# A change to a kernel

A Trainium2 kernel in Tile for eight cores. Each change is traced through the code before it is run; then its result is given, and at the end why.

## The inputs

From the reference program:

~~~python
D_MODEL = 1024
BATCH = 1
SEQ = 1024
DEPTH = 1
MEM_LEN = 256
C_CONV = D_MODEL
CONV_WIDTH = 31
SB_HEADS = 16
SB_HEAD_DIM = D_MODEL // SB_HEADS
D_ATT = SB_HEADS * SB_HEAD_DIM
N_BRANCHES = 2
D_IN = 2 * C_CONV + 3 * D_ATT + N_BRANCHES * D_MODEL
Q_BLOCK = 128
XA_HEADS = 4
XA_HEAD_DIM = D_MODEL // XA_HEADS
PEER_HEADS = 8
PEER_KEYS = 128
PEER_EXPERTS = PEER_KEYS * PEER_KEYS
PEER_QDIM = 256
PEER_HALF = PEER_QDIM // 2
PEER_TOPK = 16
TOK_BLOCK = 128
EPS = 1e-6
kernel_name = "hybrid_conv_stickbreak_peer_block"
_drawn_inputs = setup_float32
def setup_float32(seed: int = 0) -> dict:
    key = jax.random.key(0)
    ks = jax.random.split(key, 26)
    def nrm(k, shape, scale):
        return jax.random.normal(k, shape, jnp.float32) * scale
    def gain(k, shape):
        return 1.0 + 0.01 * jax.random.normal(k, shape, jnp.float32)
    L = DEPTH
    return {
        "x": nrm(ks[0], (BATCH, SEQ, D_MODEL), 1.0),
        "mem": nrm(ks[1], (BATCH, MEM_LEN, D_MODEL), 1.0),
        "norm_mix_g": gain(ks[2], (L, D_MODEL)),
        "w_in": nrm(ks[3], (L, D_MODEL, D_IN), D_MODEL ** -0.5),
        "b_gate": nrm(ks[4], (L, N_BRANCHES * D_MODEL), 0.1),
        "conv_dw_w": nrm(ks[5], (L, CONV_WIDTH, C_CONV), CONV_WIDTH ** -0.5),
        "conv_dw_b": nrm(ks[6], (L, C_CONV), 0.02),
        "conv_ln_g": gain(ks[7], (L, C_CONV)),
        "conv_ln_b": nrm(ks[8], (L, C_CONV), 0.02),
        "w_conv_out": nrm(ks[9], (L, C_CONV, D_MODEL), C_CONV ** -0.5),
        "w_attn_out": nrm(ks[10], (L, D_ATT, D_MODEL), D_ATT ** -0.5),
        "w_out": nrm(ks[11], (L, D_MODEL, D_MODEL), D_MODEL ** -0.5),
        "norm_xattn_g": gain(ks[12], (L, D_MODEL)),
        "norm_mem_g": gain(ks[13], (L, D_MODEL)),
        "w_xq": nrm(ks[14], (L, D_MODEL, D_MODEL), D_MODEL ** -0.5),
        "w_xkv": nrm(ks[15], (L, D_MODEL, 2 * D_MODEL), D_MODEL ** -0.5),
        "w_xo": nrm(ks[16], (L, D_MODEL, D_MODEL), D_MODEL ** -0.5),
        "norm_ffn_g": gain(ks[17], (L, D_MODEL)),
        "w_peer_q": nrm(ks[18], (L, D_MODEL, PEER_HEADS * PEER_QDIM), D_MODEL ** -0.5),
        "peer_sub_keys": nrm(ks[19], (L, 2, PEER_KEYS, PEER_HALF), PEER_HALF ** -0.5),
        "peer_u": nrm(ks[20], (L, PEER_EXPERTS, D_MODEL), D_MODEL ** -0.5),
        "peer_v": nrm(ks[21], (L, PEER_EXPERTS, D_MODEL), PEER_HEADS ** -0.5),
        "norm_final_g": gain(ks[22], (D_MODEL,)),
    }
def setup_float32(seed=0):
    import zlib
    import numpy as np
    out = dict(_drawn_inputs(seed))
    spreads = {}
    factors = {'norm_mix_g': 4.025,
     'conv_ln_g': 5.307,
     'conv_ln_b': 3.843,
     'norm_xattn_g': 8.0,
     'norm_mem_g': 8.0,
     'norm_ffn_g': 26.352,
     'norm_final_g': 31.792}
    for name, (base, spread) in spreads.items():
        noise = np.random.default_rng([zlib.crc32(name.encode()), seed]).standard_normal(out[name].shape)
        drawn = base * np.exp(spread * noise) if base else spread * noise
        out[name] = __import__('jax').numpy.asarray(drawn.astype(out[name].dtype))
    for name, factor in factors.items():
        out[name] = (out[name] * factor).astype(out[name].dtype)
    return out
def setup_inputs():
    return {k: jnp.asarray(v).astype(jnp.bfloat16) for k, v in setup_float32(0).items()}
~~~

## The kernel

This version passes the check below. Parts that the changes do not touch are left out, as marked.

~~~python
import random
import concourse.bass as bass
from concourse import mybir
from concourse.masks import make_identity
DT = mybir.dt
F32, BF, HF = DT.float32, DT.bfloat16, DT.float16
AL = mybir.AluOpType
AF = mybir.ActivationFunctionType
AX = mybir.AxisListType
RG = [list(range(8))]
CORES = ("core_a", "core_b", "hbm")
EPS = 1e-6
_DBG = None
def input_shard_spec():
    return {
        "conv_dw_w": (None, None, CORES),
        "conv_dw_b": (None, CORES),
        "peer_u": (None, CORES, None),
        "peer_v": (None, CORES, None),
    }
NPE, NPO = 13, 6
LIFE = {
    "xn": (16384, 0, 0), "xh": (16384, 0, 4), "xl": (16384, 0, 2),
    "wq": (2048, 0, 1), "wk": (2048, 0, 1), "wv": (2048, 0, 2),
    "wa": (2048, 0, 1), "wg": (2048, 0, 1), "wc": (2048, 0, 4), "wt": (2048, 0, 4),
    "rbc": (4096, 0, 4), "diag": (NPE * 256, 0, 3),
    "memn": (4096, 2, 6), "wxk": (2048, 2, 6), "wxv": (2048, 2, 6),
    "m0": (4096, 5, 5), "m1": (4096, 5, 5), "mh": (4096, 5, 6), "ml": (4096, 5, 6), "kv32": (2048, 5, 6), "rmb": (1024, 5, 6),
    "kvs": (2048, 5, 9), "kvall": (16384, 6, 9),
    "t0": (4096, 1, 2), "t1": (4096, 1, 2), "t2": (4096, 1, 2),
    "qh": (2048, 1, 4), "ql": (2048, 1, 4), "kh": (2048, 1, 4), "kl": (2048, 1, 4),
    "vh": (2048, 1, 4), "vl": (2048, 1, 4),
    "b0": (4096, 2, 4), "b1": (4096, 2, 4), "c0": (4128, 2, 4), "c1": (4128, 2, 4),
    "w0": (2048, 2, 4), "w1": (2048, 2, 4), "w2": (2048, 2, 4), "w3": (2048, 2, 4),
    "T0": (2048, 2, 4), "T1": (2048, 2, 4),
    "snd2": (12288, 2, 5), "u": (2112, 1, 3), "u32": (4224, 1, 3), "ya": (4096, 1, 3), "yb": (4096, 1, 3), "yc0": (4096, 1, 3), "yc1": (4096, 1, 3),
    "snd1": (4096, 2, 4), "rcv1": (4096, 4, 5), "rcv2": (12288, 5, 8),
    "Wc": (16384, 1, 5), "Wa": (16384, 3, 5), "Wo": (16384, 3, 8),
    "Wxq": (16384, 6, 9), "Wxo": (16384, 7, 10),
    "jk": (2048, 0, 0), "xo": (2048, 0, 1), "xT": (2048, 1, 8),
    "un4": (2048, 4, 11), "un5": (2048, 4, 11), "un0": (2048, 4, 11), "un1": (2048, 4, 11), "un2": (2048, 4, 11), "un3": (2048, 4, 11),
    "uT": (32768, 5, 13),
    "k0": (4096, 4, 11), "k1": (4096, 4, 11), "k2": (4096, 4, 11), "k3": (4096, 5, 11),
    "ah": (2048, 4, 11), "al": (2048, 4, 11), "bh": (2048, 5, 11), "bl": (2048, 5, 11),
    "x1": (4096, 8, 10), "p": (2048, 9, 10), "pT": (2048, 9, 10),
    "x2": (4096, 10, 18), "h3": (2048, 10, 11), "h3all": (16384, 10, 13),
    "wpo": (4096, 1, 5), "wpT": (4096, 4, 6), "Wps": (4096, 5, 9), "Wpa": (32768, 9, 17),
    "sc": (8192, 11, 12),
    "ge0": (16384, 12, 15), "ge1": (16384, 12, 17),
    "Gs0": (16384, 13, 14), "Gs1": (16384, 13, 14), "Gr0": (16384, 13, 15), "Gr1": (16384, 14, 15),
    "s00": (8192, 15, 16), "r00": (8192, 15, 16), "s10": (4096, 16, 17), "r10": (4096, 16, 17),
    "s20": (2048, 17, 18), "r20": (2048, 17, 18), "s21": (2048, 17, 18), "r21": (2048, 17, 18),
    "cand": (8192, 12, 12), "eq1": (4096, 12, 12), "eq2": (4096, 12, 12),
    "sel": (768, 12, 13), "selT": (1536, 13, 13),
    "oA0": (4096, 13, 13), "oA1": (4096, 13, 13), "oB0": (4096, 13, 13), "oB1": (4096, 13, 13),
    "x30": (2048, 16, 17), "xg0": (2048, 16, 17), "sq0": (1024, 16, 17), "xb0": (1024, 16, 17), "os0": (2048, 16, 17),
    "x31": (1024, 17, 18), "xg1": (1024, 17, 18), "sq1": (512, 17, 18), "xb1": (512, 17, 18), "os1": (2048, 17, 18),
    "x32": (1024, 18, 18), "xg2": (1024, 18, 18), "sq2": (512, 18, 18), "os2": (2048, 18, 18),
    "oa0": (16384, 16, 18), "oa1": (16384, 17, 18), "oa2": (16384, 18, 18),
}
def _pack(order, limit):
    pos = {}
    for n in order:
        sz, s, e = LIFE[n]
        sz = (sz + 31) // 32 * 32
        busy = sorted((pos[m], pos[m] + (LIFE[m][0] + 31) // 32 * 32) for m in pos
                      if not (LIFE[m][2] < s or LIFE[m][1] > e))
        o = 0
        for a, b in busy:
            if o + sz <= a:
                break
            o = max(o, b)
        pos[n] = o
        if o + sz > limit:
            return None
    return pos
def _place(limit):
    rnd = random.Random(1)
    for i in range(4000):
        mag = 0.0 if i == 0 else 0.6
        order = sorted(LIFE, key=lambda n: (-LIFE[n][0] * (1 + (LIFE[n][2] - LIFE[n][1]) / 64) * (1 + mag * rnd.random()),
                                            LIFE[n][1], n))
        pos = _pack(order, limit)
        if pos and pos["Wxq"] == pos["Wc"]:
            return pos
    raise AssertionError("SBUF plan does not fit")
def kernel(tc, ins, outs):
    nc = tc.nc
    V, S, G, PE, SY = nc.vector, nc.scalar, nc.gpsimd, nc.tensor, nc.sync
    pid = nc.partition_id()
    pos = _place(192 * 1024)
    def dump(name, ap):
        if _DBG is not None:
            _DBG(tc, name, ap)
    with tc.sbuf_pool(name="cst", bufs=1) as cp, tc.sbuf_pool(name="main", bufs=1) as mp:
        open_, pool = [], {}
        def phase(n):
            while open_:
                open_.pop().__exit__(None, None, None)
            for nm, bufs in ((("sm", 8),) if n == 2 else (("big", 3), ("sm", 2))):
                open_.append(tc.psum_pool(name="%s%d" % (nm, n), bufs=bufs))
                pool[nm] = open_[-1].__enter__()
        phase(1)
        def T(n, shape, dt):
            return mp.tile(shape, dt, name=n + "_t", tag=n, offset=pos[n])
        def big(dt=F32, w=1024):
            return pool["big"].tile([128, w], dt, name="big", tag="big")
        def sm(dt=F32, w=512):
            return pool["sm"].tile([128, w], dt, name="sm", tag="sm")
        def colls(*xs):
            with tc.collective(replica_groups=RG, shared_outs=[x[0] for x in xs], sems=len(xs)) as cc:
                incs = [cc.remote_dma_broadcast_einops(o, i, remote_sem=cc.sems[n], **{kind: pat})
                        for n, (o, i, kind, pat) in enumerate(xs)]
                for n, x in enumerate(xs):
                    cc.wait_inc(cc.sems[n], incs[n], acquire=[x[0]])
        def coll(*x):
            colls(x)
        A2A = "R p S f -> S p R f"
        AG = "R p f -> S p R f"
        def later(a, b):
            tc.add_manual_dep(a.ins, b.ins.name, mybir.DependencyInfo(mybir.DependencyClass.NoSync, mybir.DependencyReason.DATA),
                              reason="activation table order")
        def rsqrt(out, in_, scale=1.0, after=None):
            if after is not None:
                pre = S.preload_act_table_set("natural_log_exp_and_others")
                later(pre, after)
            ln = S.activation(out, in_, AF.Ln, scale=scale, bias=epsT[0:in_.shape[0], :])
            if after is not None:
                later(ln, pre)
            S.activation(out, out, AF.Exp, scale=-0.5)
        def bc(ap, n):
            return ap.unsqueeze(1).to_broadcast([128, n, ap.shape[-1]])
        def bl_(ap, n):
            return ap.unsqueeze(2).to_broadcast([128, ap.shape[1], n])
        xn = T("xn", [128, 8, 1024], BF)
        vn0 = cp.tile([8, 128], BF, name="vn0")
        S.dma_start(out=vn0[:], in_=ins["norm_mix_g"][0].rearrange("(a b) -> a b", b=128))
        xv = ins["x"][0].rearrange("(t p) d -> p t d", p=128)
        def xload(c):
            for t in range(0, 8, 4):
                SY.dma_start(out=xn[:, t:t + 4, c * 512:c * 512 + 512], in_=xv[:, t:t + 4, c * 512:c * 512 + 512])
        xload(0)
        vn = cp.tile([90, 128], BF, name="vn")
        def vrows(r, ap):
            SY.dma_start(out=vn[r:r + ap.shape[0], :], in_=ap)
        win = ins["w_in"][0].rearrange("(k p) n -> p k n", p=128)
        def wslice(n, off):
            w = T(n, [128, 8, 128], BF)
            SY.dma_start(out=w[:], in_=win[:, :, bass.ds(pid * 128 + off, 128)])
            return w
        wg = wslice("wg", 1024)
        xload(1)
        wa = wslice("wa", 0)
        wq = wslice("wq", 2048)
        wk = wslice("wk", 3072)
        wv = wslice("wv", 4096)
        vrows(0, ins["conv_dw_w"][0])
        vrows(31, ins["conv_dw_b"][:, :])
        vrows(32, ins["b_gate"][:, bass.ds(pid * 128, 128)])
        vrows(33, ins["b_gate"][:, bass.ds(pid * 128 + 1024, 128)])
        vrows(34, ins["norm_mem_g"][0].rearrange("(a b) -> a b", b=128))
        vrows(42, ins["norm_xattn_g"][0].rearrange("(a b) -> a b", b=128))
        vrows(50, ins["norm_ffn_g"][0].rearrange("(a b) -> a b", b=128))
        vrows(58, ins["conv_ln_g"][0].rearrange("(a b) -> a b", b=128))
        vrows(66, ins["conv_ln_b"][0].rearrange("(a b) -> a b", b=128))
        vrows(74, ins["norm_final_g"][:].rearrange("(a b) -> a b", b=128))
        vrows(82, ins["norm_mix_g"][0].rearrange("(a b) -> a b", b=128))
        DWW, DWB, BG0, BG1, GMEM, GXA, GFFN, LNG, LNB, GFIN = 0, 31, 32, 33, 34, 42, 50, 58, 66, 74
        xo = T("xo", [128, 1024], BF)
        SY.dma_start(out=xo[:], in_=ins["x"][0, bass.ds(pid * 128, 128), :])
        wc = wslice("wc", 5120)
        wt = wslice("wt", 6144)
        skn = cp.tile([128, 2, 128], BF, name="skn")
        SY.dma_start(out=skn[:], in_=ins["peer_sub_keys"][0].rearrange("a n c -> n a c"))
        def wfull(n, src):
            w = T(n, [128, 8, 1024], BF)
            SY.dma_start(out=w[:], in_=src.rearrange("(k p) n -> p k n", p=128))
            return w
        idf = cp.tile([128, 128], F32, name="idf")
        make_identity(nc, idf[:])
        idb = cp.tile([128, 128], BF, name="idb")
        V.tensor_copy(idb[:], idf[:])
        idh = cp.tile([128, 128], HF, name="idh")
        V.tensor_copy(idh[:], idf[:])
        onb = cp.tile([128, 128], BF, name="onb")
        V.memset(onb[:], 1.0 / 1024)
        zero = cp.tile([128, 1], F32, name="zero")
        V.memset(zero[:], 0.0)
        epsT = cp.tile([128, 1], F32, name="epsT")
        V.memset(epsT[:], EPS)
        msk = cp.tile([128, 128], BF, name="msk")
        V.memset(msk[:], 0.0)
        G.affine_select(out=msk[:], in_=msk[:], pattern=[[-1, 128]], compare_op=AL.is_gt, fill=-1e30, base=0, channel_multiplier=1)
        ioi = cp.tile([128, 128], DT.int32, name="ioi")
        G.iota(ioi[:], [[1, 128]], base=0, channel_multiplier=0)
        ioh = cp.tile([128, 128], HF, name="ioh")
        V.tensor_copy(ioh[:], ioi[:])
        tix = [0]
        def tmp():
            n = "t%d" % (tix[0] % 3)
            tix[0] += 1
            return T(n, [128, 1024], F32)
        MAN = {mybir.EngineType.PE, mybir.EngineType.Activation, mybir.EngineType.DVE}
        xh = T("xh", [128, 8, 1024], HF)
        xl = T("xl", [128, 8, 1024], HF)
        psg, psa = big(), big()
        gmx = cp.tile([128, 8], F32, name="gmx")
        ssq = cp.tile([128, 8], F32, name="ssq")
        junk = cp.tile([128, 1024], BF, name="junk")
        rst = cp.tile([128, 8], F32, name="rst")
        def xk(k):
            ps = sm(BF, 1024) if k % 3 else big(BF, 2048)
            for t in range(8):
                PE.transpose(ps[:, t * 128:(t + 1) * 128], xn[:, t, k * 128:(k + 1) * 128], idb[:])
            S.activation(xh[:, k, :], ps[:, 0:1024], AF.Copy, scale=gmx[:, k:k + 1])
            V.scalar_tensor_tensor(xl[:, k, :], ps[:, 0:1024], gmx[:, k:k + 1], xh[:, k, :], AL.mult, AL.subtract)
        def glu(w, ps, k):
            for hf in range(2):
                sl = slice(hf * 512, hf * 512 + 512)
                PE.matmul(ps[:, sl], w[:, k, :], xh[:, k, sl], start=(k == 0), stop=(k == 7))
        with tc.manual_schedule(engines=MAN):
            S.preload_act_table_set("natural_log_exp_and_others")
            pv = sm(BF, 1024)
            PE.transpose(pv[:, 0:8], vn0[:, :], idb[0:8, 0:8])
            V.tensor_copy(gmx[:], pv[:, 0:8])
            for k in range(4):
                xk(k)
            for k in range(3):
                glu(wg, psg, k)
            xk(4)
            glu(wg, psg, 3)
            xk(5)
            for k in range(2):
                glu(wa, psa, k)
            xk(6)
            for k in range(2, 4):
                glu(wa, psa, k)
            glu(wg, psg, 4)
            xk(7)
            glu(wa, psa, 4)
            for k in range(5, 8):
                glu(wg, psg, k)
                glu(wa, psa, k)
            junk2 = T("jk", [128, 1024], BF)
# ... lines 245 to 251 left out
        def gemm2(w, out):
            ps = big()
            out.append(ps)
            for hf in range(2):
                sl = slice(hf * 512, hf * 512 + 512)
                for k in range(8):
                    PE.matmul(ps[:, sl], w[:, k, :], xh[:, k, sl], start=(k == 0), stop=False)
                    PE.matmul(ps[:, sl], w[:, k, :], xl[:, k, sl], start=False, stop=(k == 7))
                yield
        def hilo(ps, nh, nl, eng):
            q32 = tmp()
            V.tensor_tensor(q32[:], ps[:], rbc[:], AL.mult)
            h = T(nh, [128, 1024], BF)
            S.activation(h[:], q32[:], AF.Copy)
            l = T(nl, [128, 1024], BF)
            eng.tensor_tensor(l[:], q32[:], h[:], AL.subtract)
            return h, l
        def go(g, n=99):
            for _ in range(n):
                if next(g, 0) == 0:
                    return
        def mem_a():
            sm2 = cp.tile([128, 2], F32, name="sm2")
            for a in range(2):
                S.activation(junk[:], memn[:, a, :], AF.Square, accum_out=sm2[:, a:a + 1])
            rsm = cp.tile([128, 2], F32, name="rsm")
# ... lines 278 to 292 left out
            for kk in range(2):
                kc = slice(kk * 4, kk * 4 + 4)
                S.activation(mh[:, kc, :], m32[kk][:], AF.Copy)
                G.tensor_tensor(ml[:, kc, :], m32[kk][:], mh[:, kc, :], AL.subtract)
            kvl.append((mh, ml, rsm))
# ... lines 298 to 324 left out
        def gate(gi, w, col):
            ps = big()
            for hf in range(2):
                sl = slice(hf * 512, hf * 512 + 512)
                for k in range(8):
                    PE.matmul(ps[:, sl], w[:, k, :], xh[:, k, sl], start=(k == 0), stop=(k == 7))
                yield
            o = snd2[:, :, 1 + gi, :]
            V.tensor_tensor(o, ps[:].rearrange("p (a b) -> p a b", b=128), rbc[:].rearrange("p (a b) -> p a b", b=128), AL.mult)
            S.activation(o, o, AF.Sigmoid, bias=vT[:, col:col + 1])
            yield
        vT = cp.tile([128, 90], F32, name="vT")
# ... lines 337 to 342 left out
        def conv_v(j0, j1):
            for j in range(NPE + NPO + j0, min(31, NPE + NPO + j1)):
                wj = vT[:, DWW + j:DWW + j + 1]
                if j == NPE + NPO:
                    V.tensor_scalar(ya[:], u32[:, j:j + 1024], wj, vT[:, DWB:DWB + 1], AL.mult, AL.add)
                else:
                    V.scalar_tensor_tensor(ya[:], u32[:, j:j + 1024], wj, ya[:], AL.mult, AL.add)
        def conv_g(j0, j1):
            for j in range(NPE + j0, min(NPE + NPO, NPE + j1)):
                wj = vT[:, DWW + j:DWW + j + 1]
                if j == NPE:
                    S.activation(yb[:], u32[:, j:j + 1024], AF.Copy, scale=wj)
                else:
                    yc = T("yc%d" % (j % 2), [128, 1024], F32)
                    S.activation(yc[:], u32[:, j:j + 1024], AF.Copy, scale=wj)
                    G.tensor_tensor(yb[:], yb[:], yc[:], AL.add)
        def wp_prep():
# ... lines 360 to 365 left out
            for g in range(2):
                S.activation(wpT[:, g, :], ps[:, g * 1024:(g + 1) * 1024], AF.Copy)
                yield
            Wps = T("Wps", [128, 8, 2, 128], HF)
            for g in range(2):
                for k4 in range(2):
                    ps = sm()
                    for k in range(4):
                        PE.matmul(ps[:, k * 128:(k + 1) * 128], wpT[:, g, (k4 * 4 + k) * 128:(k4 * 4 + k + 1) * 128], skT[:, g, :],
                                  start=True, stop=True)
                    S.activation(Wps[:, k4 * 4:k4 * 4 + 4, g, :], ps[:].rearrange("p (a b) -> p a b", b=128), AF.Copy)
            res.append(Wps)
            yield
        def conv_p(out):
            ps = big()
            out.append(ps)
            for hf in range(2):
                for j in range(NPE):
                    PE.matmul(ps[:, hf * 512:hf * 512 + 512], diag[:, j, :], u[:, j + hf * 512:j + hf * 512 + 512],
                              start=(j == 0), stop=(j == NPE - 1))
                yield
# ... lines 387 to 391 left out
        HS = (slice(0, 64), slice(64, 128))
        def qk(i):
# ... lines 394 to 396 left out
            for c0 in range(0, n, 512):
                c1 = min(n, c0 + 512)
                cs = slice(c0, c1)
                for m, (qq, kk) in enumerate(((qh, kh), (qh, kl), (ql, kh))):
# ... lines 401 to 405 left out
        def sig_b(i, zs):
            n = 128 * (i + 1)
            bs = []
            for h in range(2):
                b = T("b%d" % h, [128, 1024], F32)
                S.activation(b[:, 0:n], zs[h][:, 0:n], AF.Sigmoid, scale=-0.125)
                bs.append(b)
            return bs
# ... lines 414 to 426 left out
        def tp_a(i, ws):
            n = 128 * (i + 1)
            wTs = []
            for h in range(2):
                pt = sm(HF, 1024)
                for j in range(i + 1):
                    PE.transpose(pt[:, j * 128:(j + 1) * 128], ws[h][:, j * 128:(j + 1) * 128], idh[:])
                wT = T("T%d" % h, [128, 1024], HF)
                S.activation(wT[:, 0:n], pt[:, 0:n], AF.Copy)
                wTs.append(wT[:])
            return wTs
        def tp_b(i, wTs):
            po = sm()
            for j in range(i + 1):
                for m, vv in enumerate(vhl):
                    for h in range(2):
                        PE.matmul(po[HS[h], 0:128], vv[:, j, HS[h]], wTs[h][:, j * 128:(j + 1) * 128],
                                  start=(j == 0 and m == 0), stop=(j == i and m == 1))
            S.activation(snd2[:, i, 0, :], po[:, 0:128], AF.Copy)
        def qk_s(i):
            n = 128 * (i + 1)
            qs = slice(i * 128, i * 128 + 128)
            z = big()
            for m, (qq, kk) in enumerate(((qh, kh), (qh, kl), (ql, kh))):
                for h in range(2):
                    PE.matmul(z[:, h * 512:h * 512 + n], qq[HS[h], qs], kk[HS[h], 0:n], start=(m == 0), stop=False)
            for h in range(2):
                PE.matmul(z[:, h * 512 + n - 128:h * 512 + n], idb[:], msk[:], start=False, stop=True)
            b = T("b%d" % (i % 2), [128, 2, 512], F32)
            S.activation(b[:, :, 0:n], z[:].rearrange("p (h n) -> p h n", h=2)[:, :, 0:n], AF.Sigmoid, scale=-0.125)
            return b
        def scan_s(i, b):
            n = 128 * (i + 1)
            c = cs_[i % 2]
            for h in range(2):
                V.tensor_tensor_scan(c[:, h, 512 - n:512][:, ::-1], b[:, h, 0:n][:, ::-1],
                                     zero[:].to_broadcast([128, n]), 1.0, AL.mult, AL.add)
            w = T("w%d" % (2 + i % 2), [128, 2, 512], HF)
            V.tensor_tensor(w[:, :, 0:n], c[:, :, 513 - n:513], c[:, :, 512 - n:512], AL.subtract)
            return w
        def tp_s(i, w):
            n = 128 * (i + 1)
            pt = sm(HF, 1024)
            for h in range(2):
                for j in range(i + 1):
                    PE.transpose(pt[:, h * 512 + j * 128:h * 512 + (j + 1) * 128], w[:, h, j * 128:(j + 1) * 128], idh[:])
            wT = T("T%d" % (i % 2), [128, 2, 512], HF)
            S.activation(wT[:, :, 0:n], pt[:].rearrange("p (h n) -> p h n", h=2)[:, :, 0:n], AF.Copy)
            return [wT[:, h, :] for h in range(2)]
        def un_load(e):
            un = T("un%d" % (e % 6), [128, 1024], BF)
            SY.dma_start(out=un[:], in_=ins["peer_u"][0, e * 128:(e + 1) * 128, :])
            return un
        HK = (slice(0, 4), slice(4, 8))
        class Halves:
            def __init__(self, ts):
                self.ts = ts
            def __getitem__(self, c):
                return self.ts[c.start // 4][:].rearrange("p (a b) -> p a b", b=128)
# ... lines 486 to 499 left out
        def colsum(ap, ps, sl):
            for k in range(8):
                PE.matmul(ps[:, sl], onb[:], ap[:, k, :], start=(k == 0), stop=(k == 7))
        def r3(ap):
            return ap.rearrange("p (a b) -> p a b", b=128)
        class Split:
            def __init__(self, nh, nl, dt):
                self.h = T(nh, [128, 8, 128], dt)
                self.l = T(nl, [128, 8, 128], dt)
            def put(self, src, k):
                S.activation(self.h[:, k, :], src[:, k, :], AF.Copy)
                V.tensor_tensor(self.l[:, k, :], src[:, k, :], self.h[:, k, :], AL.subtract)
            def both(self):
                return [self.h, self.l]
        def newton_rsqrt(v, n, eng):
            i = cp.tile([128, n], DT.int32, name="nwi", tag="nwi%d" % n)
            y = cp.tile([128, n], F32, name="nwy", tag="nwy%d" % n)
            t = cp.tile([128, n], F32, name="nwt", tag="nwt%d" % n)
            V.tensor_scalar(i[:], v.bitcast(DT.int32), 1, None, AL.logical_shift_right)
            V.tensor_scalar(y[:].bitcast(DT.int32), i[:], -1, 0x5f3759df, AL.mult, AL.add)
            for _ in range(3):
                eng.tensor_scalar(t[:], y[:], y[:], v, AL.mult, AL.mult)
                eng.tensor_scalar(t[:], t[:], -0.5, 1.5, AL.mult, AL.add)
                eng.tensor_tensor(y[:], y[:], t[:], AL.mult)
            return y
        def layer_norm():
# ... lines 526 to 528 left out
            yh = T("ah", [128, 8, 128], HF)
            S.activation(yh[:], y, AF.Copy)
            yield
            ps = sm()
# ... lines 533 to 535 left out
            st = cp.tile([128, 4], F32, name="st")
# ... lines 537 to 546 left out
            rb = cp.tile([128, 256], F32, name="lnb")
            S.activation(rb[:], pr[:, 0:256], AF.Copy)
            ycn = T("k1", [128, 8, 128], F32)
            sy = T("k2", [128, 8, 128], F32)
            yo = T("ah", [128, 8, 128], HF)
            res.append(yo)
            def norm(c):
                G.tensor_tensor(ycn[:, c, :], y[:, c, :], bc(rb[:, 0:128], 4), AL.mult)
                G.tensor_tensor(ycn[:, c, :], ycn[:, c, :], bc(rb[:, 128:256], 4), AL.subtract)
            def aff(c):
                for k in range(c.start, c.stop):
                    V.tensor_scalar(ycn[:, k, :], ycn[:, k, :], vT[:, LNG + k:LNG + k + 1], vT[:, LNB + k:LNB + k + 1], AL.mult, AL.add)
                S.activation(sy[:, c, :], ycn[:, c, :], AF.Sigmoid)
            def silu(c):
                V.tensor_tensor(yo[:, c, :], sy[:, c, :], ycn[:, c, :], AL.mult)
# ... lines 562 to 572 left out
        def vproj():
# ... lines 574 to 585 left out
            vh = T("vh", [128, 8, 128], HF)
            S.activation(vh[:].rearrange("p a b -> p (a b)"), v32[:], AF.Copy)
            vl = T("vl", [128, 8, 128], HF)
            G.tensor_tensor(vl[:].rearrange("p a b -> p (a b)"), v32[:], vh[:].rearrange("p a b -> p (a b)"), AL.subtract)
# ... lines 590 to 601 left out
        def u_prep(n=1, dve=False):
            for _ in range(n):
# ... lines 604 to 615 left out
                else:
                    S.activation(o, i_, AF.Copy)
                if e + 6 < 16:
                    uns.append(un_load(e + 6))
        def rms_bc(sq, after=None):
            ps = sm()
            colsum(sq[:], ps, slice(0, 128))
            r = cp.tile([128, 128], F32, name="rms", tag="rms")
            rsqrt(r[:], ps[:, 0:128])
            return r
        with tc.manual_schedule(engines=MAN):
# ... lines 627 to 633 left out
            for hf in range(2):
                pr = sm()
                for t in range(4):
                    tt = hf * 4 + t
                    PE.matmul(pr[:, t * 128:(t + 1) * 128], rst[:, tt:tt + 1].to_broadcast([128, 128]), idf[:], start=True, stop=True)
                S.activation(rbc[:, hf * 512:hf * 512 + 512], pr[:], AF.Copy)
            for j in range(NPE):
                G.tensor_scalar(diag[:, j, :], idh[:], vT[:, DWW + j:DWW + j + 1], None, AL.mult)
# ... lines 642 to 648 left out
            V.tensor_tensor(u32[:, 30:1054], psa[:], tg[:], AL.mult)
            S.activation(u[:, 30:1054], u32[:, 30:1054], AF.Copy)
            qh, ql = hilo(pq[0], "qh", "ql", G)
            go(gk)
# ... lines 653 to 660 left out
            xT = T("xT", [128, 1024], BF)
            S.activation(xT[:], ps[:], AF.Copy)
            skT = cp.tile([128, 2, 128], BF, name="skT")
            ps = sm(BF, 1024)
# ... lines 665 to 748 left out
            def osplit(_):
                S.activation(oh[:], rcv2[:, :, 0, :], AF.Copy)
                go(mg, 1)
            go(mg, 1)
# ... lines 753 to 757 left out
            def domix(pao, c):
                V.tensor_tensor(mix[:, c, :], pao[c], rcv2[:, c, 2, :], AL.mult)
                V.tensor_tensor(mix[:, c, :], mix[:, c, :], gco[:, c, :], AL.add)
                spm.put(mix, c)
# ... lines 762 to 765 left out
            def fill1(_):
                go(wpg, 1)
                kvs.append(mem_b(*kvl[0]))
# ... lines 769 to 772 left out
            def dox1(px, c):
                V.tensor_tensor(x1[:, c, :], px[c], r3(xT[:])[:, c, :], AL.add)
                V.tensor_tensor(xg[:, c, :], x1[:, c, :], bl_(vT[:, GXA:GXA + 8], 128)[:, c, :], AL.mult)
                spx.put(xg, c)
                S.activation(sq[:, c, :], x1[:, c, :], AF.Square)
# ... lines 778 to 790 left out
            def xa_q(p, c):
                V.tensor_tensor(xq[:, c, :], p[c], bc(r1[0][:], 4), AL.mult)
                sp.put(xq, c)
            def mid(p):
                r1.append(rms_bc(sq))
                xa_q(p, HK[0])
# ... lines 797 to 799 left out
            mx = cp.tile([128, 3, 4], F32, name="mx")
# ... lines 801 to 803 left out
            def xa_score(hh):
                o = sc4[hh][:, 0:256]
                for k2 in range(2):
                    k = hh * 2 + k2
                    PE.matmul(o, sp.h[:, k, :], kvall[:, k, 0:256], start=(k2 == 0), stop=False)
                    PE.matmul(o, sp.l[:, k, :], kvall[:, k, 0:256], start=False, stop=False)
                    PE.matmul(o, sp.h[:, k, :], kvall[:, k, 256:512], start=False, stop=(k2 == 1))
            def xa_soft(hh):
                o = sc4[hh][:, 0:256]
                V.tensor_reduce(mx[:, 0, hh:hh + 1], o, AX.X, AL.max)
                V.tensor_scalar(mx[:, 1, hh:hh + 1], mx[:, 0, hh:hh + 1], -1.0 / 16, None, AL.mult)
                S.activation(ex[:, hh, :], o, AF.Exp, scale=1.0 / 16, bias=mx[:, 1, hh:hh + 1], accum_out=mx[:, 2, hh:hh + 1])
            def xa_dg(hh):
                V.reciprocal(mx[:, 2, hh:hh + 1], mx[:, 2, hh:hh + 1])
                V.tensor_scalar(dgs[hh][:], idh[:], mx[:, 2, hh:hh + 1], None, AL.mult)
            def xa_t(hh):
                pt = sm()
                for a in range(2):
                    PE.matmul(pt[:, a * 128:(a + 1) * 128], ex[:, hh, a * 128:(a + 1) * 128], dgs[hh][:], start=True, stop=True)
                V.tensor_copy(pT[:, hh * 2:hh * 2 + 2, :], r3(pt[:, 0:256]))
            def xa_out(hh):
                for d in (2 * hh, 2 * hh + 1):
                    o = pxo.ts[hh // 2][:, d % 4 * 128:(d % 4 + 1) * 128]
                    for a in range(2):
                        PE.matmul(o, kvall[:, d, 512 + a * 128:640 + a * 128], pT[:, hh * 2 + a, :], start=(a == 0), stop=False)
                        PE.matmul(o, kvall[:, d, 768 + a * 128:896 + a * 128], pT[:, hh * 2 + a, :], start=False, stop=(a == 1))
            sc4 = psc + [None, None]
            dgs = [cp.tile([128, 128], HF, name="dg%d" % hh) for hh in range(4)]
            xa_score(0)
            xa_score(1)
            xa_q(pxq, HK[1])
            xa_soft(0)
            xa_soft(1)
            u_prep(1)
            xa_dg(0)
            xa_dg(1)
            sc4[2], sc4[3] = sm(), sm()
            xa_score(2)
            xa_t(0)
            xa_score(3)
            xa_t(1)
            xa_soft(2)
            xa_soft(3)
            xa_out(0)
            u_prep(1)
            xa_out(1)
            S.activation(xoh[:, HK[0], :], pxo[HK[0]], AF.Copy)
            xa_dg(2)
            xa_dg(3)
            u_prep(1)
            xa_t(2)
            xa_t(3)
            u_prep(1)
            xa_out(2)
            xa_out(3)
            S.activation(xoh[:, HK[1], :], pxo[HK[1]], AF.Copy)
            x2 = T("x2", [128, 8, 128], F32)
            xg = T("k1", [128, 8, 128], F32)
            sq = T("k2", [128, 8, 128], BF)
            xgh = T("ah", [128, 8, 128], HF)
            def dox2(p, c):
                V.tensor_tensor(x2[:, c, :], p[c], x1[:, c, :], AL.add)
                S.activation(sq[:, c, :], x2[:, c, :], AF.Square)
                V.tensor_tensor(xg[:, c, :], x2[:, c, :], bl_(vT[:, GFFN:GFFN + 8], 128)[:, c, :], AL.mult)
                S.activation(xgh[:, c, :], xg[:, c, :], AF.Copy)
            px = gemmT(Wxo, [xoh], {(0, 1): lambda _: u_prep(2), (1, 0): lambda p: dox2(p, HK[0]), (1, 1): lambda _: u_prep(1)})
            dox2(px, HK[1])
            dump("x2", x2[:])
            u_prep(2)
            r2 = rms_bc(sq)
            h3 = T("h3", [128, 8, 128], HF)
            V.tensor_tensor(h3[:], xg[:], bc(r2[:], 8), AL.mult)
            h3all = T("h3all", [128, 8, 8, 128], HF)
            coll(h3all[:].rearrange("p r k t -> p r (k t)"), h3[:].rearrange("p k t -> p (k t)"), "repeat", AG)
            u_prep(16)
            pr2 = sm()
            for k in range(8):
                PE.matmul(pr2[:, 0:1], sq[:, k, :], onb[:, 0:1], start=(k == 0), stop=(k == 7))
            r2t = cp.tile([128, 1], F32, name="r2t")
            rsqrt(r2t[:], pr2[:, 0:1])
            sc = T("sc", [128, 16, 128], F32)
            for r2_ in range(4):
                ps = sm()
                for r in range(2):
                    for k in range(8):
                        PE.matmul(ps[:, r * 256:(r + 1) * 256], xgh[:, k, :], Wpa[:, r2_ * 2 + r, k, :], start=(k == 0), stop=(k == 7))
                S.activation(sc[:, r2_ * 4:r2_ * 4 + 4, :], r3(ps[:]), AF.Copy, scale=r2t[:])
            dump("sc", sc[:])
            phase(3)
        Vw = T("Wpa", [128, 16, 1024], BF)
        SY.dma_start(out=Vw[:], in_=ins["peer_v"][0].rearrange("(e p) d -> p e d", p=128))
        ge = [T("ge%d" % h, [128, 16, 512], BF) for h in range(2)]
        def a_unit(n):
            h, e = n // 8, n % 8 * 2
            ps = big()
            for e2 in range(2):
                for k in range(8):
                    PE.matmul(ps[:, e2 * 512:e2 * 512 + 512], uT[:, k, (e + e2) * 128:(e + e2 + 1) * 128],
                              h3all[:, :, k, h * 64:h * 64 + 64], start=(k == 0), stop=(k == 7))
            S.activation(ge[h][:, e:e + 2, :].rearrange("p e t -> p (e t)"), ps[:], AF.Gelu_apprx_tanh)
        NA = 9
        for n in range(NA):
            a_unit(n)
        TV = cp.tile([128, 16, 16], F32, name="TV")
        TI = cp.tile([128, 16, 16], DT.uint32, name="TI")
        for g in range(16):
            V.max(TV[:, g, 0:8], sc[:, g, :])
            V.max_index(TI[:, g, 0:8], TV[:, g, 0:8], sc[:, g, :])
            V.match_replace(sc[:, g, :], TV[:, g, 0:8], sc[:, g, :], -3e38)
            V.max(TV[:, g, 8:16], sc[:, g, :])
            V.max_index(TI[:, g, 8:16], TV[:, g, 8:16], sc[:, g, :])
        TF = cp.tile([128, 16, 16], HF, name="TF")
        V.tensor_copy(TF[:], TI[:])
        cand = T("cand", [128, 8, 16, 16], F32)
        TVv = TV[:].rearrange("p (h a) k -> p h a k", a=2)
        TFv = TF[:].rearrange("p (h a) k -> p h a k", a=2)
        V.tensor_tensor(cand[:], TVv[:, :, 0, :].unsqueeze(3).to_broadcast([128, 8, 16, 16]),
                        TVv[:, :, 1, :].unsqueeze(2).to_broadcast([128, 8, 16, 16]), AL.add)
        BV = cp.tile([128, 8, 16], F32, name="BV")
        BI = cp.tile([128, 8, 16], DT.uint32, name="BI")
        for h in range(8):
            ch = cand[:, h].rearrange("p a b -> p (a b)")
            V.max(BV[:, h, 0:8], ch)
            V.max_index(BI[:, h, 0:8], BV[:, h, 0:8], ch)
            V.match_replace(ch, BV[:, h, 0:8], ch, -3e38)
            V.max(BV[:, h, 8:16], ch)
            V.max_index(BI[:, h, 8:16], BV[:, h, 8:16], ch)
        AR = cp.tile([128, 8, 16], DT.uint32, name="AR")
        BR = cp.tile([128, 8, 16], DT.uint32, name="BR")
        V.tensor_scalar(AR[:], BI[:], 4, None, AL.logical_shift_right)
        V.tensor_scalar(BR[:], BI[:], 15, None, AL.bitwise_and)
        sel = T("sel", [128, 3, 128], HF)
        shp = [128, 8, 16, 16]
        for a, rk in enumerate((AR, BR)):
            rp = cp.tile([128, 128, 2], HF, name="rp%d" % a)
            V.tensor_copy(rp[:], rk[:].rearrange("p h k -> p (h k)").unsqueeze(2).to_broadcast([128, 128, 2]))
            eq = T("eq%d" % (a + 1), [128, 128, 16], HF)
            b4 = [128, 128, 8, 2]
            V.tensor_tensor(eq[:].rearrange("p n (a b) -> p n a b", b=2), rp[:].unsqueeze(2).to_broadcast(b4),
                            ioh[:, 0:16].rearrange("p (a b) -> p a b", b=2).unsqueeze(1).to_broadcast(b4), AL.is_equal)
            e4 = eq[:].rearrange("p (h k) a -> p h k a", h=8)
            V.tensor_tensor(e4, e4, TFv[:, :, a, :].unsqueeze(2).to_broadcast(shp), AL.mult)
            for wd in (8, 4, 2):
                V.tensor_tensor(eq[:, :, 0:wd], eq[:, :, 0:wd], eq[:, :, wd:2 * wd], AL.add)
            V.tensor_tensor(sel[:, a, :], eq[:, :, 0], eq[:, :, 1], AL.add)
        gt = cp.tile([128, 8, 16], F32, name="gt")
        V.tensor_tensor(gt[:], BV[:], BV[:, :, 0:1].to_broadcast([128, 8, 16]), AL.subtract)
        S.activation(gt[:], gt[:], AF.Exp)
        gs = cp.tile([128, 8], F32, name="gs")
        V.tensor_reduce(gs[:], gt[:], AX.X, AL.add)
        V.reciprocal(gs[:], gs[:])
        V.tensor_tensor(sel[:, 2, :].rearrange("p (h k) -> p h k", k=16), gt[:], bl_(gs[:], 16), AL.mult)
        dump("sel", sel[:])
        ps = sm(HF, 1024)
        for a in range(3):
            PE.transpose(ps[:, a * 128:(a + 1) * 128], sel[:, a, :], idh[:])
        selT = T("selT", [128, 384, 2], HF)
        V.tensor_copy(selT[:], ps[:, 0:384].unsqueeze(2).to_broadcast([128, 384, 2]))
        Gs = [T("Gs%d" % h, [128, 128, 64], HF) for h in range(2)]
        Gr = []
        NT = 16
        b4 = [128, NT, 64, 2]
        iob = ioh[:].rearrange("p (a b) -> p a b", b=2).unsqueeze(1).to_broadcast(b4)
        def g_unit(n):
            t0 = n * NT
            oA = T("oA%d" % (n % 2), [128, NT, 64, 2], HF)
            oB = T("oB%d" % (n % 2), [128, NT, 64, 2], HF)
            def row(a):
                return selT[:, a * 128 + t0:a * 128 + t0 + NT, :].unsqueeze(2).to_broadcast(b4)
            V.tensor_tensor(oB[:], iob, row(1), AL.is_equal)
            if n < 4 and n % 2 == 0:
                G.tensor_tensor(oB[:, 0:8], oB[:, 0:8], row(2)[:, 0:8], AL.mult)
                V.tensor_tensor(oB[:, 8:16], oB[:, 8:16], row(2)[:, 8:16], AL.mult)
            else:
                V.tensor_tensor(oB[:], oB[:], row(2), AL.mult)
            V.tensor_tensor(oA[:], iob, row(0), AL.is_equal)
            for j0 in range(0, NT, 8):
                ps = big()
                for j in range(8):
                    PE.matmul(ps[:, j * 128:(j + 1) * 128], oB[:, j0 + j, :, :].rearrange("p a b -> p (a b)"),
                              oA[:, j0 + j, :, :].rearrange("p a b -> p (a b)"), start=True, stop=True)
                o = Gs[t0 // 64][:, :, (t0 + j0) % 64:(t0 + j0) % 64 + 8].rearrange("p i t -> p t i")
                S.activation(o, r3(ps[:]), AF.Copy)
        def g_coll(h):
            g = T("Gr%d" % h, [128, 8, 16, 64], HF)
            coll(g[:].rearrange("p r i t -> p r (i t)"), Gs[h][:].rearrange("p (s i) t -> p s (i t)", s=8), "rearrange", A2A)
            Gr.append(g)
        n = NA
        for g in range(4):
            a_unit(n)
            n += 1
            g_unit(g)
        g_coll(0)
        for g in range(4, 8):
            if n < 16:
                a_unit(n)
                n += 1
            g_unit(g)
        def weigh(h):
            for e in range(0, 16, 4):
                o = ge[h][:, e:e + 4, :].rearrange("p e (r t) -> p e r t", r=8)
                V.tensor_tensor(o, o, Gr[h][:, :, e:e + 4, :].rearrange("p r e t -> p e r t"), AL.mult)
        PARTS = ((0, 0, 64), (1, 0, 32), (1, 32, 32))
        got = [[], [], []]
        def v_part(p, pieces=1):
            h, t0, nt = PARTS[p]
            nd = 128 // nt
            for q in range(pieces):
                nq = 8 // pieces
                snd = T("s%d%d" % (p, q), [128, 8, nq, nt], BF)
                for dq in range(0, nq, nd):
                    ps = big()
                    for dd in range(nd):
                        d = q * nq + dq + dd
                        for e in range(16):
                            PE.matmul(ps[:, dd * 8 * nt:(dd + 1) * 8 * nt], Vw[:, e, d * 128:(d + 1) * 128],
                                      ge[h][:, e, :].rearrange("p (r t) -> p r t", r=8)[:, :, t0:t0 + nt],
                                      start=(e == 0), stop=(e == 15))
                            if e % 4 == 3 and (dd < nd - 1 or e < 15):
                                yield
                    S.activation(snd[:, :, dq:dq + nd, :].rearrange("p r d t -> p d r t"),
                                 ps[:].rearrange("p (d r t) -> p d r t", d=nd, r=8), AF.Copy)
                    if dq + nd < nq:
                        yield
                rc = T("r%d%d" % (p, q), [128, 8, nq, nt], BF)
                coll(rc[:].rearrange("p r d t -> p r (d t)"), snd[:].rearrange("p r d t -> p r (d t)"), "rearrange", A2A)
                got[p].append(rc)
                yield
        def share(p, osb):
            h, t0, nt = PARTS[p]
            oall = T("oa%d" % p, [nt, 8, 1024], BF)
            coll(oall[:], osb[:], "repeat", AG)
            SY.dma_start(out=outs[0][0].rearrange("(r p) d -> p r d", r=8)[h * 64 + t0:h * 64 + t0 + nt], in_=oall[:])
        def finish(p):
            h, t0, nt = PARTS[p]
            x3 = T("x3%d" % p, [128, 8, nt], F32)
            rc = got[p][0]
            for r in range(8):
                V.tensor_tensor(x3[:], rc[:, r, :, :], x2[:, :, h * 64 + t0:h * 64 + t0 + nt] if r == 0 else x3[:], AL.add)
            sq = T("sq%d" % p, [128, 8, nt], BF)
            S.activation(sq[:], x3[:], AF.Square)
            xg_ = T("xg%d" % p, [128, 8, nt], F32)
            V.tensor_tensor(xg_[:], x3[:], bl_(vT[:, GFIN:GFIN + 8], nt), AL.mult)
            yield
            pf = sm()
            for d in range(8):
                PE.matmul(pf[:, 0:nt], onb[:], sq[:, d, :], start=(d == 0), stop=(d == 7))
            fb = cp.tile([128, 64], F32, name="fb%d" % p)
            S.activation(fb[:, 0:nt], pf[:, 0:nt], AF.Sqrt, bias=epsT[:])
            V.reciprocal(fb[:, 0:nt], fb[:, 0:nt])
            xb = T("xb%d" % p, [128, 8, nt], BF)
            V.tensor_tensor(xb[:], xg_[:], bc(fb[:, 0:nt], 8), AL.mult)
            yield
            pt = sm(BF, 1024)
            for d in range(8):
                PE.transpose(pt[0:nt, d * 128:(d + 1) * 128], xb[:, d, :], idb[:])
            osb = T("os%d" % p, [nt, 1024], BF)
            S.activation(osb[:], pt[0:nt, :], AF.Copy)
            share(p, osb)
            yield
        def finish_last(p):
            h, t0, nt = PARTS[p]
            w = 8 * nt
            x3 = T("x3%d" % p, [128, 8, nt], F32)
            ps = sm()
            wq_ = w // len(got[p])
            for q, rc in enumerate(got[p]):
                for r in range(8):
                    PE.matmul(ps[:, q * wq_:(q + 1) * wq_], idb[:], rc[:, r, :, :].rearrange("p d t -> p (d t)"),
                              start=(r == 0), stop=(r == 7))
            V.tensor_tensor(x3[:], ps[:, 0:w].rearrange("p (d t) -> p d t", t=nt), x2[:, :, h * 64 + t0:h * 64 + t0 + nt], AL.add)
            sq = T("sq%d" % p, [128, 8, nt], BF)
            S.activation(sq[:], x3[:], AF.Square)
            xg_ = T("xg%d" % p, [128, 8, nt], HF)
            V.tensor_tensor(xg_[:], x3[:], bl_(vT[:, GFIN:GFIN + 8], nt), AL.mult)
            pf = sm()
            for d in range(8):
                PE.matmul(pf[0:nt, 0:1], sq[:, d, :], onb[:, 0:1], start=(d == 0), stop=(d == 7))
            f1 = cp.tile([64, 1], F32, name="f1")
            S.activation(f1[0:nt, :], pf[0:nt, 0:1], AF.Sqrt, bias=epsT[0:nt, :])
            V.reciprocal(f1[0:nt, :], f1[0:nt, :])
            pts = [sm(HF, 1024), big(HF, 2048)]
            for d in range(8):
                PE.transpose(pts[d // 4][0:nt, d % 4 * 128:(d % 4 + 1) * 128], xg_[:, d, :], idh[:])
            osb = T("os%d" % p, [nt, 1024], BF)
            S.activation(osb[:, 0:512], pts[0][0:nt, 0:512], AF.Copy, scale=f1[0:nt, :])
            V.tensor_scalar(osb[:, 512:1024], pts[1][0:nt, 0:512], f1[0:nt, :], None, AL.mult)
            share(p, osb)
        with tc.manual_schedule(engines={mybir.EngineType.PE, mybir.EngineType.Activation, mybir.EngineType.DVE}):
            weigh(0)
            g_coll(1)
            go(v_part(0))
            weigh(1)
            f0, v1 = finish(0), v_part(1)
            go(f0, 1)
            go(v1, 24)
            go(f0, 1)
            go(v1, 5)
            go(f0, 1)
            go(v1)
            f1_, v2 = finish(1), v_part(2, 2)
            go(f1_, 1)
            go(v2, 20)
            go(f1_, 1)
            go(v2, 4)
            go(f1_, 1)
            go(v2)
            finish_last(2)
        while open_:
            open_.pop().__exit__(None, None, None)
~~~

## The check

Each version is built for the chip and then run in the instruction-level simulator with its race detector on. The run must end, and the outputs must be finite and agree with the reference within bounds. A version can fail by a data race, a semaphore race, a deadlock, NaN or inf, wrong values, a read of memory that it has not written, or a refusal by the build. The simulator fills memory that was never written with NaN and refuses most reads of bytes that still belong to an earlier tile. Tile gives a tile its slot at its first write; tiles of one tag take their slots in the order in which the code first writes them, while other ready work may be reordered; a deadlock over slots is found when the kernel is built.

## Change 1, to the kernel above

~~~diff
--- before.py
+++ after.py
@@ -49,14 +49,16 @@
     "ge0": (16384, 12, 15), "ge1": (16384, 12, 17),
     "Gs0": (16384, 13, 14), "Gs1": (16384, 13, 14), "Gr0": (16384, 13, 15), "Gr1": (16384, 14, 15),
     "s00": (8192, 15, 16), "r00": (8192, 15, 16), "s10": (4096, 16, 17), "r10": (4096, 16, 17),
-    "s20": (2048, 17, 18), "r20": (2048, 17, 18), "s21": (2048, 17, 18), "r21": (2048, 17, 18),
+    "s20": (2048, 17, 18), "r20": (2048, 17, 18), "s30": (1024, 17, 18), "r30": (1024, 17, 18),
+    "s31": (1024, 17, 18), "r31": (1024, 17, 18),
     "cand": (8192, 12, 12), "eq1": (4096, 12, 12), "eq2": (4096, 12, 12),
     "sel": (768, 12, 13), "selT": (1536, 13, 13),
     "oA0": (4096, 13, 13), "oA1": (4096, 13, 13), "oB0": (4096, 13, 13), "oB1": (4096, 13, 13),
     "x30": (2048, 16, 17), "xg0": (2048, 16, 17), "sq0": (1024, 16, 17), "xb0": (1024, 16, 17), "os0": (2048, 16, 17),
     "x31": (1024, 17, 18), "xg1": (1024, 17, 18), "sq1": (512, 17, 18), "xb1": (512, 17, 18), "os1": (2048, 17, 18),
-    "x32": (1024, 18, 18), "xg2": (1024, 18, 18), "sq2": (512, 18, 18), "os2": (2048, 18, 18),
-    "oa0": (16384, 16, 18), "oa1": (16384, 17, 18), "oa2": (16384, 18, 18),
+    "x32": (512, 17, 18), "xg2": (512, 17, 18), "sq2": (256, 17, 18), "xb2": (256, 17, 18), "os2": (2048, 17, 18),
+    "x33": (512, 18, 18), "xg3": (256, 18, 18), "sq3": (256, 18, 18), "os3": (2048, 18, 18), "oa3": (16384, 18, 18),
+    "oa0": (16384, 16, 18), "oa1": (16384, 17, 18), "oa2": (16384, 17, 18),
 }
 def _pack(order, limit):
     pos = {}
@@ -1003,13 +1005,13 @@
             for e in range(0, 16, 4):
                 o = ge[h][:, e:e + 4, :].rearrange("p e (r t) -> p e r t", r=8)
                 V.tensor_tensor(o, o, Gr[h][:, :, e:e + 4, :].rearrange("p r e t -> p e r t"), AL.mult)
-        PARTS = ((0, 0, 64), (1, 0, 32), (1, 32, 32))
-        got = [[], [], []]
+        PARTS = ((0, 0, 64), (1, 0, 32), (1, 32, 16), (1, 48, 16))
+        got = [[], [], [], []]
         def v_part(p, pieces=1):
             h, t0, nt = PARTS[p]
-            nd = 128 // nt
+            nq = 8 // pieces
+            nd = min(128 // nt, nq)
             for q in range(pieces):
-                nq = 8 // pieces
                 snd = T("s%d%d" % (p, q), [128, 8, nq, nt], BF)
                 for dq in range(0, nq, nd):
                     ps = big()
@@ -1022,7 +1024,7 @@
                             if e % 4 == 3 and (dd < nd - 1 or e < 15):
                                 yield
                     S.activation(snd[:, :, dq:dq + nd, :].rearrange("p r d t -> p d r t"),
-                                 ps[:].rearrange("p (d r t) -> p d r t", d=nd, r=8), AF.Copy)
+                                 ps[:, 0:nd * 8 * nt].rearrange("p (d r t) -> p d r t", d=nd, r=8), AF.Copy)
                     if dq + nd < nq:
                         yield
                 rc = T("r%d%d" % (p, q), [128, 8, nq, nt], BF)
@@ -1048,7 +1050,7 @@
             pf = sm()
             for d in range(8):
                 PE.matmul(pf[:, 0:nt], onb[:], sq[:, d, :], start=(d == 0), stop=(d == 7))
-            fb = cp.tile([128, 64], F32, name="fb%d" % p)
+            fb = cp.tile([128, 64], F32, name="fb%d" % p, tag="fb%d" % (p % 2))
             S.activation(fb[:, 0:nt], pf[:, 0:nt], AF.Sqrt, bias=epsT[:])
             V.reciprocal(fb[:, 0:nt], fb[:, 0:nt])
             xb = T("xb%d" % p, [128, 8, nt], BF)
@@ -1101,13 +1103,20 @@
             go(v1, 5)
             go(f0, 1)
             go(v1)
-            f1_, v2 = finish(1), v_part(2, 2)
+            f1_, v2 = finish(1), v_part(2)
             go(f1_, 1)
-            go(v2, 20)
+            go(v2, 24)
             go(f1_, 1)
             go(v2, 4)
             go(f1_, 1)
             go(v2)
-            finish_last(2)
+            f2, v3 = finish(2), v_part(3, 2)
+            go(f2, 1)
+            go(v3, 20)
+            go(f2, 1)
+            go(v3, 4)
+            go(f2, 1)
+            go(v3)
+            finish_last(3)
         while open_:
             open_.pop().__exit__(None, None, None)
~~~

### Trace

1. Hunks in order.
- LIFE: `s21`/`r21` go. `s30`, `r30`, `s31`, `r31` (1024 B, 17–18), `xb2`, `x33`, `xg3`, `sq3`, `os3` and `oa3` are added. `x32`, `xg2`, `sq2` shrink, and they, `os2` and `oa2` start at 17.
- PARTS: four parts, the last two of 16 tokens each. `got` has four lists.
- `v_part`: `nq` is hoisted and `nd = min(128 // nt, nq)`.
- `v_part` evacuation: reads `ps[:, 0:nd * 8 * nt]`.
- `finish`: `fb` takes the tag `fb0` or `fb1` by parity, in `cp`.
- Tail: part 2 in one piece through `finish(2)`, part 3 in two pieces, then `finish_last(3)`.

2. Do the LIFE sizes match the tiles? `s20`/`r20` are [128, 8, 8, 16] BF = 2048 B. `s3q`/`r3q` are [128, 8, 4, 16] BF = 1024 B. `x32` and `xg2` are [128, 8, 16] F32 = 512 B; `sq2` and `xb2` are BF, 256 B. `x33` is 512 B. `xg3` is HF in `finish_last`, so 256 B; `sq3` is 256 B. `os2`/`os3` are 2048 B, and `oa2`/`oa3` are 8*1024*2 = 16384 B. All match, so no tile overruns its offset.

3. Does every name exist? `finish(2)` asks for `x32`, `sq2`, `xg2`, `xb2`, `os2`, `oa2`. `finish_last(3)` asks for `x33`, `sq3`, `xg3`, `os3`, `oa3`. `v_part(3, 2)` asks for `s30`, `r30`, `s31`, `r31`. All have an entry, so `pos[n]` raises no KeyError.

4. Do the intervals still describe the use? `Wpa` and `ge1` end at 17, and `v_part(3)` still reads them. Tiles starting at 18 may lie over them. These are `x33`, `xg3`, `sq3`, `os3` and `oa3`, all written inside `finish_last(3)`, which is traced after the draining `go(v3)`. Tiles of parts 2 and 3 that are live during `v_part(3)` start at 17, so the packer keeps them off `Wpa`, `ge1`, `s10`, `r10` and each other. Tiles ending at 16 (`s00`, `r00`) have their last readers in `v_part(0)` and in the first step of `finish(0)`, before any 17 tile. No tile therefore waits on a reader that stands behind it.

5. Does the plan fit? Live at 17: `Wpa` 32768, `ge1` 16384, three `oa` tiles 49152, `x2` 4096, `s10`/`r10` 8192, `s20`/`r20` 4096, four part-3 buffers 4096, part-0 temporaries 8192, part-1 temporaries 5120, part-2 temporaries 3584. That is 135680 B against 196608 B. Phases with larger sums are not changed. The extra names do shift the random draws, and `Wxq == Wc` must still be met; the first trial uses `mag` 0.0 and ignores the draws. Of the large tiles only `oa2` gains length, and it meets just the 17–18 tiles. `x2` may be displaced, but the 10–18 interval has slack. The packing cannot be run by hand, so a small risk stays.

6. `cp` growth: `finish(2)` requests `name="fb2"` with tag `fb0`, so it takes fb0's slot and `cp` does not grow. Can that deadlock or race? fb0's last reader is `V.tensor_tensor(xb[:], xg_[:], bc(...))` in the second step of `finish(0)`, far ahead of the Sqrt that writes fb2. Tile orders that release before the ScalarE write. Closed.

7. `v_part(2)`, pieces 1: `nq`=8, `nd`=min(8,8)=8, one `dq` trip. `dd`=0 writes columns 0:128, `dd`=3 writes 384:512, `dd`=4 writes 512:640, `dd`=7 writes 896:1024. No output crosses the 512-column bank edge. Four groups share a bank, each with `start=(e == 0)`. Does a later start spoil an earlier group? By the Trainium skill's PSUM page `first_mm` clears bits over the bank and leaves data; each earlier group has finished its 16 matmuls, so its sums stay. The evacuation reads 8*8*16 = 1024 columns, all written.

8. `v_part(3, 2)`: `nq`=4, `nd`=min(8,4)=4. `dd`=3 writes 384:512, and the evacuation is `ps[:, 0:512]` viewed as d=4, r=8, t=16. The unwritten second bank is not read. `d = q*4 + dd` gives 0..3, then 4..7. Old parts: part 0 has nd 2 and 1024 columns, part 1 has nd 4 and 1024, both unchanged. The moving slice `[:, :, 48:64]` lies inside t=64.

9. Generator counts. Part 2 yields 8*4-1 = 31 times, then once after its collective. `go(v2, 24)`, `go(v2, 4)` and the final `go(v2)` run it to the end, so `got[2]` holds `r20` before `finish(2)` starts. Part 3 yields 15+1 per piece: `go(v3, 20)` covers piece 0, its collective and four yields of piece 1; 4 more follow, then the rest. `got[3]` then has two entries. Every `finish` is stepped three times, which reaches `share`.

10. PSUM pool slots: `finish(2)` takes `sm` for `pf` and `pt`; `finish_last(3)` takes `sm` for `ps`, `pf`, `pts[0]`, and a `big`. Could two `sm` slots lock? `pf` is read by the Sqrt before `pt` is first written, and `pt` is drained by the `osb` copy. In `finish_last`, `ps` is read by the x3 add, traced before `pf`'s matmuls, and `pts[0]` waits on that finished read. No cycle arises under the fixed engine order.

11. `finish_last(3)`: `w`=128, `wq_`=64. q=0 writes 0:64 with d 0..3, q=1 writes 64:128 with d 4..7; the view `(d t)` with t=16 puts d=4 at column 64. q=1's start clears bits after q=0 has completed. `pf[0:16, 0:1]` and the transposes into partitions 0:16 start at partition 0. The f16 transposes write runs of 128 elements, even and aligned.

12. Collectives: r20's inner run is 128 elements, r30's 64 elements (128 B). That is slower, but nothing in it alters values. `R p S f -> S p R f` is applied to matching [128, 8, 64] shapes. Two collectives are added, with the same order on every core. Incoming remote writes to `oa3` may fall on old `Wpa` bytes of a peer; `shared_outs` and `acquire` give Tile the destination, whose slot requires the earlier tile's release. How many semaphores the builder keeps is not shown.

13. Output rows: h*64+t0 gives 0:64, 64:96, 96:112 and 112:128 of each core's 128. They are disjoint and complete. The x2 slices use the same ranges.

14. Nothing found fails. The riskiest new access is the half-filled PSUM read of part 3, closed by `ps[:, 0:nd * 8 * nt]`, followed by the reuse of `Wpa` bytes by `oa3`, closed by `finish_last(3)` coming after `go(v3)`. Remaining doubt lies in the packing search. The forecast is a pass.

Verdict before the run: it passes the check (chance of passing: 85 in 100).

### Result

The version passed the check.

## Why change 1 passed

A near version deadlocked:

~~~text
concourse.bass_interp.DeadlockException: Deadlock detected!
Tile r30_t_3581 (needed by I-3582, InstRemoteDMABroadcastHostgenTriggerAnt from kernel.py::113) is waiting for a slot of tag 'r30' of pool 'main' (bufs=1); live tiles on the bytes of that tag's free slots: ge1_t_2320.
Tile x32_t_3501 (needed by I-3502, InstTensorTensor from kernel.py::1044) is waiting for a slot of tag 'x32' of pool 'main' (bufs=1); live tiles on the bytes of that tag's free slots: ge1_t_2320.
If tiles on the same bytes must be live at the same time, give one of them other bytes, for example with offset= or a larger ring window.
[cut]
~~~

From that version to this one:

~~~diff
--- before.py
+++ after.py
@@ -50,6 +50,6 @@
     "Gs0": (16384, 13, 14), "Gs1": (16384, 13, 14), "Gr0": (16384, 13, 15), "Gr1": (16384, 14, 15),
     "s00": (8192, 15, 16), "r00": (8192, 15, 16), "s10": (4096, 16, 17), "r10": (4096, 16, 17),
-    "s20": (2048, 17, 18), "r20": (2048, 17, 18), "s30": (1024, 18, 18), "r30": (1024, 18, 18),
-    "s31": (1024, 18, 18), "r31": (1024, 18, 18),
+    "s20": (2048, 17, 18), "r20": (2048, 17, 18), "s30": (1024, 17, 18), "r30": (1024, 17, 18),
+    "s31": (1024, 17, 18), "r31": (1024, 17, 18),
     "cand": (8192, 12, 12), "eq1": (4096, 12, 12), "eq2": (4096, 12, 12),
     "sel": (768, 12, 13), "selT": (1536, 13, 13),
@@ -57,7 +57,7 @@
     "x30": (2048, 16, 17), "xg0": (2048, 16, 17), "sq0": (1024, 16, 17), "xb0": (1024, 16, 17), "os0": (2048, 16, 17),
     "x31": (1024, 17, 18), "xg1": (1024, 17, 18), "sq1": (512, 17, 18), "xb1": (512, 17, 18), "os1": (2048, 17, 18),
-    "x32": (512, 18, 18), "xg2": (512, 18, 18), "sq2": (256, 18, 18), "xb2": (256, 18, 18), "os2": (2048, 18, 18),
+    "x32": (512, 17, 18), "xg2": (512, 17, 18), "sq2": (256, 17, 18), "xb2": (256, 17, 18), "os2": (2048, 17, 18),
     "x33": (512, 18, 18), "xg3": (256, 18, 18), "sq3": (256, 18, 18), "os3": (2048, 18, 18), "oa3": (16384, 18, 18),
-    "oa0": (16384, 16, 18), "oa1": (16384, 17, 18), "oa2": (16384, 18, 18),
+    "oa0": (16384, 16, 18), "oa1": (16384, 17, 18), "oa2": (16384, 17, 18),
 }
 def _pack(order, limit):
~~~

The likeliest break is byte reuse in the tail. `v_part(3, 2)` reads `ge1` and `Vw` (tag `Wpa`), both ending at 17, while `finish(2)` is interleaved with it. `_pack` lets two names share bytes when `LIFE[m][2] < s`, so a tile marked 18 may lie on `ge1`.

The near version marked `x32`, `r30` and their companions 18. Its message says `x32_t_3501` (needed by I-3502, InstTensorTensor) and `r30_t_3581` (needed by I-3582) wait on bytes held by live `ge1_t_2320`.

The cycle through `x32` follows from the code. Its write opens `finish(2)`; `sq2` derives from it; `pf` reads `sq2`. After `go(v3, 20)`, PE is traced in fixed order: `pf` first, then the remaining 48 of piece 1's 64 matmuls, which read `ge1`. So `x32` waits for matmuls queued behind its own consumer. The message is cut, so this queue chain is likely; `r30` being enough alone is not run.

Here `"x32": (512, 17, 18)`, `"r30": (1024, 17, 18)` and their companions overlap `ge1`'s 12–17, so `_pack` separates them. Only `x33`, `xg3`, `sq3`, `os3`, `oa3` start at 18, first written in `finish_last(3)` after `go(v3)` drains. The rule: a tile needs bytes whose earlier tile is released (message).

On a chip. No chip run of this version is shown, and a pass in the simulator leaves that open.

The trace in hindsight. The forecast was right. Step 4 decided it: tiles live during `v_part(3)` start at 17, off `ge1` and `Wpa`. It did not trace the PE cycle.
Step 5, "it meets just the 17–18 tiles", is false: `oa2` also overlaps `Wpa` (9–17), `ge1` (12–17), `x2` (10–18), `oa0` (16–18) and the 16–17 tiles; its 135680 B recounts.
Step 12 names `acquire` beside `shared_outs`: `acquire` also makes this core's later accesses wait for the count. The message ties the slot wait to the broadcast.
The pass settles step 5's packing doubt and, for the simulator, step 12's semaphore doubt.

To carry over. When a part is split so that one part's `finish` interleaves with the next part's matmuls, give every buffer written before the last matmul a lifetime overlapping the operands those matmuls still read, and check the fixed PE order for a consumer standing ahead of those reads.
